# A change to a kernel

A Trainium2 kernel in raw Bass. Each change is traced through the code before it is run; then its result is given, and at the end why.

## The inputs

From the reference program:

~~~python
D_MODEL = 1024
BATCH = 1
SEQ = 2048
DEPTH = 1
DEC_BATCH = 8
DEC_SEQ = 8
PAST_LEN = 8192
PAGE_SIZE = 128
N_HEADS_A = 4
DK = 64
DV = 2 * DK
ROT = DK // 4
ROPE_THETA = 500000.0
A_WIDTH = N_HEADS_A * DV
QK_WIDTH = N_HEADS_A * 2 * DK
B_WIDTH = D_MODEL - A_WIDTH
N_GROUPS_B = 4
C_B = B_WIDTH // N_GROUPS_B
CHUNK = 128
IN_WIDTH = 2 * QK_WIDTH + A_WIDTH + 2 * B_WIDTH
N_EXPERT_GROUPS = 4
EXPERTS_PER_GROUP = 8
N_EXPERTS = N_EXPERT_GROUPS * EXPERTS_PER_GROUP
TOP_K = 2
D_EXPERT = 512
EXPERT_BLOCK = 128
Q_BLOCK = 128
EPS = 1e-6
NEG = -1e30
kernel_name = "hymba_diffattn_chunkgmlp_hmoe_step"
_drawn_inputs = setup_inputs
def setup_inputs(seed: int = 0) -> dict:
    key = jax.random.key(seed)
    ks = jax.random.split(key, 32)
    n_pages = PAST_LEN // PAGE_SIZE
    n_used = DEC_BATCH * n_pages
    n_pool = n_used + n_used // 4
    f32 = jnp.float32
    def nrm(k, shape, s):
        return jax.random.normal(k, shape, f32) * s
    def gain(k, shape):
        return 1.0 + 0.1 * jax.random.normal(k, shape, f32)
    page_table = jax.random.permutation(ks[4], n_pool)[:n_used].reshape(DEC_BATCH, n_pages).astype(jnp.int32)
    return {
        "x_prompt": nrm(ks[0], (BATCH, SEQ, D_MODEL), 1.0),
        "x_sample": nrm(ks[1], (DEC_BATCH, DEC_SEQ, D_MODEL), 1.0),
        "cache_k": nrm(ks[2], (DEPTH, n_pool, PAGE_SIZE, N_HEADS_A, 2, DK), 1.0),
        "cache_v": nrm(ks[3], (DEPTH, n_pool, PAGE_SIZE, N_HEADS_A, DV), 1.0),
        "page_table": page_table,
        "c_prompt": nrm(ks[5], (BATCH, D_MODEL), 1.0),
        "c_sample": nrm(ks[6], (DEC_BATCH, D_MODEL), 1.0),
        "w_ada": nrm(ks[7], (DEPTH, D_MODEL, 6 * D_MODEL), D_MODEL ** -0.5),
        "b_ada": nrm(ks[8], (DEPTH, 6 * D_MODEL), 0.02),
        "g_norm1": gain(ks[9], (DEPTH, D_MODEL)),
        "w_in": nrm(ks[10], (DEPTH, D_MODEL, IN_WIDTH), D_MODEL ** -0.5),
        "lam_p": nrm(ks[11], (DEPTH, 4, DK), 0.1),
        "g_attn": gain(ks[12], (DEPTH, N_HEADS_A, DV)),
        "g_v": gain(ks[13], (DEPTH, B_WIDTH)),
        "w_s": nrm(ks[14], (DEPTH, N_GROUPS_B, CHUNK, CHUNK), CHUNK ** -0.5),
        "b_s": gain(ks[15], (DEPTH, N_GROUPS_B, CHUNK)),
        "g_mlp": gain(ks[16], (DEPTH, B_WIDTH)),
        "w_out": nrm(ks[17], (DEPTH, D_MODEL, D_MODEL), D_MODEL ** -0.5),
        "g_norm2": gain(ks[18], (DEPTH, D_MODEL)),
        "w_router_g": nrm(ks[19], (DEPTH, D_MODEL, N_EXPERT_GROUPS), D_MODEL ** -0.5),
        "b_router_g": nrm(ks[20], (DEPTH, N_EXPERT_GROUPS), 0.01),
        "w_router_e": nrm(ks[21], (DEPTH, D_MODEL, N_EXPERTS), D_MODEL ** -0.5),
        "b_router_e": nrm(ks[22], (DEPTH, N_EXPERTS), 0.01),
        "w_exp_gate": nrm(ks[23], (DEPTH, N_EXPERTS, D_MODEL, D_EXPERT), D_MODEL ** -0.5),
        "w_exp_up": nrm(ks[24], (DEPTH, N_EXPERTS, D_MODEL, D_EXPERT), D_MODEL ** -0.5),
        "w_exp_down": nrm(ks[25], (DEPTH, N_EXPERTS, D_EXPERT, D_MODEL), D_EXPERT ** -0.5),
        "g_final": gain(ks[26], (D_MODEL,)),
    }
def setup_inputs(seed=0):
    import zlib
    import numpy as np
    out = dict(_drawn_inputs(seed))
    spreads = {}
    factors = {'b_router_g': 3.659, 'b_router_e': 4.988}
    for name, (base, spread) in spreads.items():
        noise = np.random.default_rng([zlib.crc32(name.encode()), seed]).standard_normal(out[name].shape)
        drawn = base * np.exp(spread * noise) if base else spread * noise
        out[name] = __import__('jax').numpy.asarray(drawn.astype(out[name].dtype))
    for name, factor in factors.items():
        out[name] = (out[name] * factor).astype(out[name].dtype)
    return out
~~~

## The kernel

This version passes the check below. Parts that the changes do not touch are left out, as marked.

~~~python
import math
from contextlib import ExitStack
import numpy as np
import concourse.bass as bass
from concourse import mybir
F32 = mybir.dt.float32
I32 = mybir.dt.int32
ALU = mybir.AluOpType
ACT = mybir.ActivationFunctionType
AX = mybir.AxisListType
ds = bass.ds
P = 128
D = 1024
KD = D // P
SEQ = 2048
NT = SEQ // P
DB, DQ = 8, 8
ST = DB * DQ
# ... lines 19 to 34 left out
NTOK = SEQ + ST
UNIT = 64
NU = (2 * NTOK + NE * (UNIT - 1)) // UNIT
# ... lines 38 to 43 stand in the diff
W_IN_ORDER = (4, 3, 0, 1, 2)
SURE_BLOCKS = -(-2 * NTOK // P // 2) * 2
MOD_SHIFT1, MOD_GAIN1, MOD_GATE1, MOD_SHIFT2, MOD_GAIN2, MOD_GATE2 = range(6)
def waited(eng, sem, value):
    if not isinstance(value, int) or value > 0:
        eng.wait_ge(sem, value)
def stage_semaphore(nc, used, name):
    used.append(nc.alloc_semaphore(name=name))
    return used[-1]
class Chain:
    def __init__(self, eng, sem, base=0):
        self.eng, self.sem, self.base, self.n = eng, sem, base, 0
    def step(self, ins):
        ins.then_inc(self.sem, 1)
        self.n += 1
    def wait(self):
        self.eng.wait_ge(self.sem, self.base + self.n)
# ... lines 61 to 63 left out
def modulation_inputs(nc, ctx, mem):
    def sb(name, shape):
        return ctx.enter_context(nc.sbuf_tensor(name, shape, F32))
    def sem(name):
# ... lines 68 to 79 stand in the diff
        "b_in": [sem(f"b_ada_in{r}") for r in range(ADA_RING)],
    }
def load_ada_chunk(sp, io, m, c):
    cols = slice(c * 512, (c + 1) * 512)
    r = c % ADA_RING
    sp.dma_start(m["w_ring"][r], io["w_ada"][0].rearrange("(k p) n -> p k n", p=P)[:, :, cols]).then_inc(m["w_in"][r], 16)
    sp.dma_start(m["b_rows"][0:32, r, :], io["b_ada"][:, cols].broadcast_to([32, 512])).then_inc(m["b_in"][r], 16)
def load_w_in(sp, io, mem, c):
    cols = slice(c * 512, (c + 1) * 512)
    sp.dma_start(mem["w_in"][:, :, cols], io["w_in"][0].rearrange("(k p) n -> p k n", p=P)[:, :, cols])\
        .then_inc(mem["w_in_loaded"][c], 16)
def modulation(nc, io, mod_dram, mem, m, small):
    with ExitStack() as ctx:
        def sb(name, shape, dt=F32):
            return ctx.enter_context(nc.sbuf_tensor(name, shape, dt))
        def sem(name):
# ... lines 96 to 107 stand in the diff
        ps_m = ctx.enter_context(nc.psum_tensor("mod_ps_m", [P, 2, 512], F32))
        ps_s = ctx.enter_context(nc.psum_tensor("mod_ps_s", [P, 2, 512], F32))
# ... lines 110 to 118 left out
        with nc.Block() as block:
            @block.sync
            def _(sp):
                sp.dma_start(c_rows[0:1, :], io["c_prompt"]).then_inc(c_in, 16)
                sp.dma_start(c_rows[1:NC9, :], io["c_sample"]).then_inc(c_in, 16)
# ... lines 124 to 131 stand in the diff
                    load_ada_chunk(sp, io, m, c)
                load_w_in(sp, io, mem, W_IN_ORDER[0])
            @block.tensor
            def _(pe):
                pe.wait_ge(silu_done, 1)
                for k in range(KD):
                    last = pe.transpose(ps_t[:, k, 0:NC9], c_silu[:, k * P:(k + 1) * P], ident[0:NC9, 0:NC9])
                last.then_inc(ct_done, 1)
                pe.wait_ge(ct_ready, 1)
                for c in range(CH + 1):
                    if c < CH:
# ... lines 143 to 145 left out
                        for k in range(KD):
                            g = 32 * (k % 4)
                            last = pe.matmul(ps_m[g:g + 32, c % 2, :], c_T[:, k, :], w_ring[c % ADA_RING][:, k, :],
                                             start=(k < 4), stop=(k >= KD - 4), skip_group_check=True)
                        last.then_inc(row_done, 1)
                    if c >= 1:
# ... lines 152 to 155 left out
                        pe.matmul(ps_s[0:ROWS, b, :], sel[:], m_row[:, b, :], start=True, stop=True).then_inc(spread_done, 1)
            @block.scalar
            def _(act):
# ... lines 159 to 161 left out
                for c in range(CH):
                    act.wait_ge(spread_ready, c + 1)
                    part, half = c // 2, c % 2
                    act.dma_start(mod_dram[part, :, half * 512:(half + 1) * 512], spread[:, c % 4, :]).then_inc(stored[c % 4], 16)
                for r in range(4):
                    act.wait_ge(stored[r], 16 * (CH // 4))
            @block.vector
            def _(dve):
                nc.vector.memset(c_T[:], 0.0).then_inc(zeroed, 1)
# ... lines 171 to 174 left out
                nc.vector.tensor_copy(c_T[:, :, 0:NC9], ps_t[:, :, 0:NC9]).then_inc(ct_ready, 1)
                for c in range(CH + 1):
                    if c < CH:
# ... lines 178 to 182 left out
                                                ALU.add).then_inc(row_ready, 1)
                    if c >= 1:
# ... lines 185 to 194 stand in the diff
                            nc.vector.tensor_copy(spread[:, j % 4, :], ps_s[0:ROWS, j % 2, :]).then_inc(spread_ready, 1)
def prompt_mod(dram, part):
    return dram["mod"][part, 0:1, :].broadcast_to([P, D])
def sample_mod(dram, part):
    return dram["mod"][part, 1:1 + ST, :]
def front(nc, io, out, dram, mem):
    with ExitStack() as ctx:
        def sb(name, shape, dt=F32):
            return ctx.enter_context(nc.sbuf_tensor(name, shape, dt))
        def sem(name):
            return stage_semaphore(nc, used, name)
        ident, used = mem["ident"], mem["used_semaphores"]
        w = mem["w_in"]
        kT, V = mem["kT"], mem["V"]
# ... lines 209 to 215 left out
        hT = sb("hT", [P, KD, P])
# ... lines 217 to 231 left out
        tr = ctx.enter_context(nc.psum_tensor("tr", [P, 8, P], F32))
        mix = ctx.enter_context(nc.psum_tensor("mix", [P, GB, P], F32))
        ZQ, ZK, ZV, ZU, ZG = range(5)
# ... lines 235 to 262 left out
        kT_ready = sem("kT_ready")
        obT_ready = sem("obT_ready")
        k_out = sem("k_out")
        v_out = sem("v_out")
        cv_out = sem("cv_out")
# ... lines 268 to 277 stand in the diff
            @block.sync
            def _(sp):
                sp.dma_start(gain[0:ST, :], sample_mod(dram, MOD_GAIN1)).then_inc(par_in, 16)
                sp.dma_start(shift[0:ST, :], sample_mod(dram, MOD_SHIFT1)).then_inc(par_in, 16)
                sp.dma_start(g_v[:], io["g_v"].broadcast_to([P, BW])).then_inc(par_in, 16)
                sp.dma_start(g_mlp[:], io["g_mlp"].broadcast_to([P, BW])).then_inc(par_in, 16)
# ... lines 284 to 290 stand in the diff
                        if p is None:
                            sp.dma_start(gain[:], prompt_mod(dram, MOD_GAIN1)).then_inc(par_p_in, 16)
                            sp.dma_start(shift[:], prompt_mod(dram, MOD_SHIFT1)).then_inc(par_p_in, 16)
                        sp.sem_inc(held_sp, 1)
                        sp.dma_start(x[:], io["x_prompt"][0, ds(nxt * P, P), :]).then_inc(x_in, 16)
                each_tile(sp, step)
            @block.gpsimd
            def _(pool):
                def step(n, p, R, last):
                    if p is not None:
                        pool.wait_ge(qk_ready, n + 1)
                        pool.sem_inc(held_pool, 1)
                        pool.dma_start(out["k_prompt"][ds(p * P, P), :], qk[:, QKW:2 * QKW]).then_inc(k_out, 16)
                        pool.wait_ge(v_ready, n + 1)
                        pool.sem_inc(held_pool, 1)
                        pool.dma_start(out["v_prompt"][ds(p * P, P), :], V[:, ds(p, 1), :]).then_inc(v_out, 16)
                        pool.wait_ge(qT_ready, n + 1)
                        pool.sem_inc(held_pool, 1)
                        pool.dma_start(dram["qT"][ds(p, 1)], qT[:]).then_inc(q_out, 16)
                        pool.wait_ge(obT_ready, n + 1)
                        pool.sem_inc(held_pool, 1)
                        pool.dma_start(dram["obT"][ds(p, 1)], obT[:]).then_inc(ob_out, 16)
                        pool.wait_ge(k_out, (n + 1) * 16)
                        pool.wait_ge(v_out, (n + 1) * 16)
                        pool.wait_ge(q_out, n * 16)
                        pool.wait_ge(ob_out, n * 16)
                    else:
                        pool.wait_ge(vn_ready, 1)
                        pool.dma_start(out["cv_sample"], vn[0:ST, :]).then_inc(cv_out, 16)
                        pool.wait_ge(qk_ready, 1)
                        pool.dma_start(out["k_sample"], qk[0:ST, QKW:2 * QKW]).then_inc(k_out, 16)
                        pool.wait_ge(v_ready, 1)
                        pool.dma_start(out["v_sample"], V_new[:]).then_inc(v_out, 16)
                        pool.wait_ge(cv_out, 16)
                        pool.wait_ge(k_out, 16)
                        pool.wait_ge(v_out, 16)
                each_tile(pool, step)
            @block.tensor
            def _(pe):
                def transpose_h(n, R):
                    pe.wait_ge(h_ready, n + 1)
                    for k in range(KD):
                        last = pe.transpose(z[:, ZQ + k // 4, (k % 4) * P:(k % 4) * P + R], h[0:R, k * P:(k + 1) * P],
                                            ident[0:R, 0:R])
# ... lines 335 to 340 stand in the diff
                            waited(pe, gv_ready, n)
                        if c == ZU:
                            waited(pe, u_ready, n)
                        if c == ZV:
                            waited(pe, v_ready, n)
                        if who == 0:
                            pe.wait_ge(mem["w_in_loaded"][c], 16)
                        for k in range(KD):
# ... lines 349 to 354 stand in the diff
                            for g in range(GB):
                                last = pe.matmul(mix[0:R, g, :], wsT[who][0:R, g, 0:R], vn[0:R, g * P:(g + 1) * P],
                                                 start=True, stop=True)
                            last.then_inc(mix_done, 1)
                    if not last_tile:
                        pe.wait_ge(qk_ready, n + 1)
# ... lines 361 to 366 stand in the diff
                    pe.wait_ge(ob_ready, n + 1)
                    for b in range(GB):
                        last = pe.transpose(mix[:, b, 0:R], ob[0:R, b * P:(b + 1) * P], ident[0:R, 0:R])
                    last.then_inc(obT_done, 1)
# ... lines 371 to 373 left out
            def _(act):
# ... lines 375 to 378 left out
                def hT_copy(n, R):
                    act.wait_ge(hT_done, n + 1)
                    nc.scalar.activation(hT[:, :, 0:R],
                                         z[:, ZQ:ZQ + 2, :].rearrange("p a (b r) -> p (a b) r", r=P)[:, :, 0:R],
                                         ACT.Copy).then_inc(hT_ready, 1)
                def step(n, p, R, last):
                    act.wait_ge(z_done[ZG], n + 1)
                    nc.scalar.activation(gv[0:R, :], z[0:R, ZG, :], ACT.Gelu_apprx_tanh).then_inc(gv_ready, 1)
                    act.wait_ge(z_done[ZU], n + 1)
                    waited(act, ob_ready, n)
                    nc.scalar.activation(u[0:R, :], z[0:R, ZU, :], ACT.Gelu_apprx_tanh).then_inc(u_ready, 1)
                    root(gv_ss, gv_std, n, R, 0, GB, P)
                    act.wait_ge(z_done[ZK], n + 1)
                    waited(act, qkT_done, n)
                    waited(act, k_out, 16 * n)
                    nc.scalar.activation(qk[0:R, :], z[0:R, ZQ:ZQ + 2, :].rearrange("p a b -> p (a b)"),
                                         ACT.Copy).then_inc(qk_copied, 1)
                    if not last:
                        root(x_ss, x_std, n + 1, P, 4, 1, D)
                    act.wait_ge(z_done[ZV], n + 1)
                    act.sem_inc(held_act, 1)
                    dst = V_new[:] if p is None else V[:, ds(p, 1), :]
                    nc.scalar.activation(dst, z[0:R, ZV, :], ACT.Copy).then_inc(v_ready, 1)
                    root(ob_ss, ob_std, n, R, 16, GB, P)
                    if not last:
                        hT_copy(n + 1, P)
                    act.wait_ge(qkT_done, n + 1)
# ... lines 406 to 417 stand in the diff
            LINKS = 14
            @block.vector
            def _(dve):
                v = nc.vector
                def norm_x(n, R, chain):
                    dve.wait_ge(x_in, 16 * (n + 1))
                    if isinstance(n, int) and n == 1:
# ... lines 425 to 432 left out
                def group_norm(src, dst, gains, R, s, ss, std, done, n, chain):
# ... lines 434 to 440 left out
                    v.tensor_tensor(dst[0:R, :], sq[0:R, :], gains[0:R, :], ALU.mult).then_inc(done, 1)
                def step(n, p, R, last):
                    who = int(p is not None)
                    chain = Chain(dve, own, n * LINKS + 2)
# ... lines 445 to 450 stand in the diff
                    tab = rope_at(n, R)
                    chain.step(v.tensor_tensor(r1[0:R], zz[:, :, 0:hr].unsqueeze(2).to_broadcast([R, 16, 2, hr]),
                                               tab(0), ALU.mult))
                    chain.link(v.tensor_tensor(r2[0:R], zz[:, :, hr:ROT].unsqueeze(2).to_broadcast([R, 16, 2, hr]),
                                               tab(1), ALU.mult))
# ... lines 456 to 461 stand in the diff
                    dve.wait_ge(mix_done, n + 1)
                    dve.wait_ge(u_ready, n + 1)
                    waited(dve, obT_done, n)
                    for g in range(GB):
                        chain.step(v.scalar_tensor_tensor(out=u[0:R, g * P:(g + 1) * P], in0=mix[0:R, g, :],
                                                          scalar=bs[who][0:R, g:g + 1], in1=u[0:R, g * P:(g + 1) * P],
                                                          op0=ALU.add, op1=ALU.mult))
# ... lines 469 to 478 stand in the diff
def constants():
    f = np.float32
    inv = (f(500000.0) ** (-np.arange(0, ROT, 2, dtype=f) / f(ROT))).astype(f)
    pos = np.zeros((NT + 1, P), f)
    pos[0, :ST] = PAST + np.arange(ST) % DQ
    pos[1:] = np.arange(SEQ).reshape(NT, P)
# ... lines 485 to 489 left out
    sel = np.zeros((P, 1 + ST), f)
    for j in range(4):
        sel[32 * j, 0] = 1
        sel[32 * j + 1 + s // DQ, 1 + s] = 1
# ... lines 494 to 506 left out
    return {
# ... lines 508 to 511 left out
        "c_sel": sel,
# ... lines 513 to 520 left out
        "c_tok": (np.arange(P)[:, None] + np.array([SEQ] + [P * i for i in range(NT)])[None, :]).astype(f),
# ... lines 522 to 538 left out
def attention_order():
    steps, heads = DB * STEPS, NT * H
# ... lines 541 to 588 left out
def attention(nc, io, dram, mem):
    with ExitStack() as ctx:
        def sb(name, shape, dt=F32):
            return ctx.enter_context(nc.sbuf_tensor(name, shape, dt))
        def sem(name):
            return stage_semaphore(nc, mem["used_semaphores"], name)
# ... lines 595 to 597 left out
        NG = NT // 4
# ... lines 599 to 601 left out
        ident = mem["ident"]
        kT, V = mem["kT"], mem["V"]
# ... lines 604 to 691 left out
        def wait_turned(eng, *what):
            m = turn_at[what]
            eng.wait_ge(bank_turned[m % BANKS], m // BANKS + 1)
        def wait_bank_free(eng, *what):
            m = turn_at[what]
            waited(eng, bank_kept[m % BANKS], m // BANKS)
        def wait_kept(eng, *what):
            m = turn_at[what]
            eng.wait_ge(bank_kept[m % BANKS], m // BANKS + 1)
# ... lines 701 to 708 left out
        head_of = [g for g in range(NT * H) for _ in range(chunks(g))]
        def pages(eng, cache, layout, ring, n, u, arrived):
            for j in range(PS):
                page = eng.value_load(table[0:1, ds(n * PS + j, 1)], min_val=0, max_val=cache.shape[1] - 1)
                eng.dma_start(ring[:, u, j, :], cache[0, ds(page, 1)].rearrange(layout)).then_inc(arrived[u], 16)
        with nc.Block() as block:
            @block.sync
            def _(sp):
# ... lines 717 to 726 left out
                def load_q(i):
                    waited(sp, c_done, chunk_at(4 * (i - 1)) if i >= 2 else 0)
                    sp.dma_start(q[:, i % 2], dram["qT"][i]).then_inc(q_in[i % 2], 16)
                def store_o(i):
                    sp.wait_ge(po_kept, 4 * (i + 1))
                    sp.dma_start(dram["o"][i], o[:, i % 2, :]).then_inc(o_out[i % 2], 16)
# ... lines 733 to 736 left out
                for what, *where in order:
                    if what == "load_k":
                        load_k(*where)
                    elif what == "load_q":
                        load_q(*where)
                    elif what == "store_o":
# ... lines 743 to 745 left out
                for u in range(2):
                    sp.wait_ge(o_out[u], 16 * (NT // 2))
# ... lines 748 to 756 left out
            def _(pe):
                pe.wait_ge(q_made, 2)
                for b in range(DB):
                    for h in range(H):
                        last = pe.matmul(ps_s[32 * h:32 * h + 32, b * ST:(b + 1) * ST], q_all[:, b, h, :], kT_new[:, h, :],
                                         start=True, stop=True, skip_group_check=True)
                last.then_inc(new_done, 1)
                pe.wait_ge(e_new, DB)
                for b in range(DB):
                    last = pe.transpose(ps_pT_new[0:ST, b, :], probs_new[:, b, :], ident[:])
                last.then_inc(pT_new_done, 1)
                pe.wait_ge(pT_new_kept, 1)
                for b in range(DB):
                    for h in range(H):
                        last = pe.matmul(ps_o_new[32 * h:32 * h + 32, b, :], pT_new[:, b, 32 * h:32 * h + 32],
                                         V_new[:, h * DV:(h + 1) * DV], start=True, stop=True, skip_group_check=True)
                last.then_inc(pv_new, 1)
                pe.wait_ge(o_new_kept, 1)
                def turn_k(n, h):
# ... lines 776 to 778 left out
                    for j in range(PS):
                        last = pe.transpose(turned("turn_k", n, h)[:, j * P:(j + 1) * P],
                                            k_ring[:, n % K_RING, j, h * P:(h + 1) * P], ident[:])
# ... lines 782 to 1038 left out
def project(nc, io, dram, mem):
    with ExitStack() as ctx:
        def sb(name, shape, dt=F32):
            return ctx.enter_context(nc.sbuf_tensor(name, shape, dt))
        def sem(name):
            return ctx.enter_context(nc.semaphore(name))
        NR = NEG_G + NE
        T = NT + 1
        ident, eps = mem["ident"], mem["eps"]
# ... lines 1048 to 1102 left out
        with nc.Block() as block:
            @block.sync
            def _(sp):
                def load(k):
                    u = k % 2
                    if k:
                        if k >= 3:
                            sp.wait_ge(o_used, k - 2)
                        sp.dma_start(o[:, u, :], dram["o"][k - 1]).then_inc(o_in[u], 16)
                        if k >= 3:
                            sp.wait_ge(w_done, k - 1)
                        sp.dma_start(obT[:, u], dram["obT"][k - 1]).then_inc(ob_in[u], 16)
# ... lines 1115 to 1118 left out
                sp.dma_start(g_attn[:], io["g_attn"].rearrange("o h e -> o (h e)").broadcast_to([P, AW])).then_inc(gains_in, 16)
                for half in range(2):
                    cols = slice(half * 512, (half + 1) * 512)
                    sp.dma_start(w_out[:, :, cols], io["w_out"][0].rearrange("(k p) n -> p k n", p=P)[:, :, cols])\
                        .then_inc(w_out_in[half], 16)
                load(0)
                for dst, part in ((gate1, MOD_GATE1), (gain2, MOD_GAIN2), (shift2, MOD_SHIFT2)):
                    sp.dma_start(dst[0:ST, 0, :], sample_mod(dram, part)).then_inc(mods_in, 16)
                    sp.dma_start(dst[:, 1, :], prompt_mod(dram, part)).then_inc(mods_in, 16)
                load(1)
                sp.dma_start(b_r[:, 0:NEG_G], io["b_router_g"].broadcast_to([P, NEG_G])).then_inc(router_in, 16)
                sp.dma_start(b_r[:, NEG_G:], io["b_router_e"].broadcast_to([P, NE])).then_inc(router_in, 16)
# ... lines 1131 to 1136 left out
            def _(pool):
                nc.gpsimd.memset(zeros[:], 0.0).then_inc(zeroed, 1)
                pool.wait_ge(zeroed, 1)
                for k in range(T):
# ... lines 1141 to 1147 left out
                    pool.dma_start(dram["x2"][at, :], x2[0:R, u, :]).then_inc(x2_out[u], 16)
                    pool.wait_ge(h2_ready, k + 1)
                    pool.dma_start(dram["h2"][at, :], h2[0:R, u, :]).then_inc(h2_out[u], 16)
# ... lines 1151 to 1155 left out
            def _(pe):
# ... lines 1157 to 1163 left out
                def mix(k, half):
                    u, R = k % 2, rows(k)
                    if k == 0:
                        pe.wait_ge(w_out_in[half], 16)
# ... lines 1168 to 1292 left out
def routing(nc, io, mem, r):
    with ExitStack() as ctx:
        def sb(name, shape, dt=F32):
            return ctx.enter_context(nc.sbuf_tensor(name, shape, dt))
        def sem(name):
            return ctx.enter_context(nc.semaphore(name))
# ... lines 1299 to 1302 left out
        before = sb("before", [P, P])
# ... lines 1304 to 1329 left out
        late = sb("rt_late", [P, 2, T])
# ... lines 1331 to 1336 left out
        half = sb("rt_half", [P, 1])
# ... lines 1338 to 1497 left out
def experts(nc, io, dram, mem, r):
    with ExitStack() as ctx:
        def sb(name, shape, dt=F32):
            return ctx.enter_context(nc.sbuf_tensor(name, shape, dt))
        def sem(name):
            return ctx.enter_context(nc.semaphore(name))
        ident = mem["ident"]
# ... lines 1505 to 1547 left out
        with nc.Block() as block:
            @block.sync
            def _(sp):
# ... lines 1551 to 1571 left out
                def store_y(b, u):
                    sp.wait_ge(y_kept, b + 1)
                    sp.sem_inc(held_sp, 1)
                    sp.dma_start(dram["y"][ds(b * P, P), :], y[:, u, :]).then_inc(y_out[u], 16)
                def step(b, u, i):
                    load_g(b)
                    load_u(b)
                    if not isinstance(b, int) or b >= 3:
                        store_y(b - 3, 1 - u)
                    if not isinstance(b, int) or b >= 1:
                        load_d(b - 1)
# ... lines 1583 to 1602 left out
            def _(pe):
# ... lines 1604 to 1608 left out
                def wide(n, w):
                    for k in range(KD):
                        for s in range(2):
                            rows = slice(UNIT * s, UNIT * (s + 1))
                            last = pe.matmul(ps_gu[rows, n, :], xT[:, k, rows], w[:, s, k, :],
                                             start=(k == 0), stop=(k == KD - 1), skip_group_check=True)
# ... lines 1615 to 1623 left out
                def turn_h(b):
                    pe.wait_ge(hh_ready, b + 1)
                    for k in range(KF):
                        last = pe.transpose(ps_h[:, k, :], hh[:, k * P:(k + 1) * P], ident[:])
                    last.then_inc(hT_done, 1)
                def down(b, u, i):
# ... lines 1630 to 1633 left out
                    for half in range(2):
                        for k in range(KF):
                            for s in range(2):
                                rows = slice(UNIT * s, UNIT * (s + 1))
                                last = pe.matmul(ps_y[rows, half, :], hT[:, k, rows], wd[:, s, k, half * 512:(half + 1) * 512],
                                                 start=(k == 0), stop=(k == KF - 1), skip_group_check=True)
                    last.then_inc(y_done, 1)
                def step(b, u, i):
                    gate_up(b, u, i)
                    turn_x(b + 1, 1 - u, i + u)
                    if not (isinstance(b, int) and b == 0):
                        down(b - 1, 1 - u, i + u - 1)
                    turn_h(b)
# ... lines 1647 to 1649 left out
            def _(act):
# ... lines 1651 to 1661 left out
                def step(b, u, i):
                    silu(b)
                    keep_x(b + 1)
                    if not (isinstance(b, int) and b == 0):
                        keep_y(b - 1, 1 - u, i + u - 1)
# ... lines 1667 to 1670 left out
                def step(b, u, i):
                    waited(dve, hT_done, b)
                    dve.wait_ge(up_done, b + 1)
                    dve.wait_ge(sg_ready, b + 1)
                    nc.vector.tensor_tensor(hh[:], ps_gu[:, 1, :], sg[:], ALU.mult).then_inc(hh_ready, 1)
                    dve.wait_ge(hT_done, b + 1)
                    nc.vector.tensor_copy(hT[:], ps_h[:]).then_inc(hT_kept, 1)
                each_block(dve, step, lambda pairs: None)
def combine(nc, io, out, dram, mem, r):
    with ExitStack() as ctx:
        def sb(name, shape, dt=F32):
            return ctx.enter_context(nc.sbuf_tensor(name, shape, dt))
        def sem(name):
            return ctx.enter_context(nc.semaphore(name))
# ... lines 1685 to 1695 left out
        held_sp, held_pool, held_act, held_dve = (sem(f"c_held_{e}") for e in ("sp", "pool", "act", "dve"))
# ... lines 1697 to 1706 left out
        def each_tile(eng, step):
            for n in range(RING):
                step(n, n, 0)
            with eng.Fori(1, NT // RING - 1) as i:
                for u in range(RING):
                    step(RING * i + u, u, i)
            for n in range(NT - RING, NT + 1):
                step(n, n % RING, n // RING)
        def is_sample(n):
            return isinstance(n, int) and n == NT
        with nc.Block() as block:
            @block.sync
            def _(sp):
                sp.dma_start(gate2[:, 0, :], prompt_mod(dram, MOD_GATE2)).then_inc(par_in, 16)
                sp.dma_start(gate2[0:ST, 1, :], sample_mod(dram, MOD_GATE2)).then_inc(par_in, 16)
                sp.dma_start(g_final[:], io["g_final"].rearrange("(o d) -> o d", o=1).broadcast_to([P, D])).then_inc(par_in, 16)
                def load(n, u, i):
                    waited(sp, out_ready, n - RING + 1)
                    sp.sem_inc(held_sp, 1)
                    if is_sample(n):
                        sp.dma_start(x[0:ST, u, :], dram["x2"][SEQ:NTOK, :]).then_inc(x_in[u], 16)
                    else:
                        sp.dma_start(x[:, u, :], dram["x2"][ds(n * P, P), :]).then_inc(x_in[u], 16)
                each_tile(sp, load)
            @block.gpsimd
            def _(pool):
                def gather(n, u, i):
# ... lines 1734 to 1736 left out
                    for k, dst in ((0, ya), (1, yb)):
# ... lines 1738 to 1741 left out
                        pool.indirect_dma_start(dst[:, u, :], None, dram["y"][:, :],
# ... lines 1743 to 1745 left out
            def _(act):
# ... lines 1747 to 1766 left out
                def step(n, u, i):
                    if not is_sample(n):
                        scale(n + 1, (u + 1) % RING, i + (u == RING - 1))
                    root(n, u)
                    if not (isinstance(n, int) and n == 0):
                        store(n - 1, (u - 1) % RING)
                scale(0, 0, 0)
                each_tile(act, step)
                store(NT, 0)
                for u in range(RING):
                    act.wait_ge(stored[u], 16 * (NT // RING + (u == 0)))
            @block.vector
            def _(dve):
# ... lines 1780 to 1798 left out
                def step(n, u, i):
                    c = Chain(dve, own, (LINKS + 1) * n - (0 if isinstance(n, int) and n == 0 else 1))
                    mix(n, u, i, c)
                    if not (isinstance(n, int) and n == 0):
                        finish(n - 1, (u - 1) % RING, i - (u == 0), c)
                dve.wait_ge(par_in, 48)
                each_tile(dve, step)
                finish(NT, 0, NT // RING, Chain(dve, own, (LINKS + 1) * (NT + 1) - 1))
def small_inputs(nc, ctx, mem):
    def sb(name, shape):
        return ctx.enter_context(nc.sbuf_tensor(name, shape, F32))
# ... lines 1810 to 1817 left out
def load_small(nc, eng, io, mem, w):
    def load(dst, src):
        eng.dma_start(dst, src).then_inc(w["in"], 16)
# ... lines 1821 to 1828 left out
    load(w["lam_rows"][:], io["lam_p"].broadcast_to([P, 4, DK]))
    load(mem["rope"][:], io["c_rope"])
def setup(nc, mem, w):
    with ExitStack() as ctx:
        def sb(name, shape, dt=F32):
            return ctx.enter_context(nc.sbuf_tensor(name, shape, dt))
        def sem(name):
            return stage_semaphore(nc, mem["used_semaphores"], name)
        ident = mem["ident"]
# ... lines 1838 to 1851 left out
        with nc.Block() as block:
# ... lines 1853 to 1878 left out
            def _(pe):
                pe.wait_ge(masked, 1 + GB)
                for g in range(GB):
                    pe.transpose(pt[:, g, :], ws[:, g, :], ident[:])
                    last = pe.transpose(pts[0:ST, g * ST:(g + 1) * ST], ws_s[:, g, :], ident[0:ST, 0:ST])
                last.then_inc(turned, 1)
def program(nc, io, out):
    def scratch(name, shape):
        return nc.dram_tensor(name, shape, F32).ap()
    dram = {
        "mod": scratch("scratch_mod", [6, 1 + ST, D]),
        "qT": scratch("scratch_qT", [NT, P, H, P]),
        "o": scratch("scratch_o", [NT, P, AW]),
        "obT": scratch("scratch_obT", [NT, P, GB, P]),
# ... lines 1893 to 1896 left out
    with ExitStack() as ctx:
        def sb(name, shape, dt=F32, ctx=ctx):
            return ctx.enter_context(nc.sbuf_tensor(name, shape, dt))
        ident = sb("ident", [P, P])
        mem = {
            "ident": ident,
            "eps": sb("eps", [P, 1]),
            "lam": sb("lam", [P, 1]),
            "lg": sb("router_logits", [P, NT + 1, NEG_G + NE]),
            "w_in_loaded": [ctx.enter_context(nc.semaphore(f"w_in_loaded{c}")) for c in range(INW // 512)],
# ... lines 1907 to 1910 left out
        with ExitStack() as attn:
            mem["kT"] = sb("kT", [P, H, SEQ], ctx=attn)
            mem["V"] = sb("V", [P, NT, AW], ctx=attn)
# ... lines 1914 to 1916 left out
            with ExitStack() as proj:
                mem["w_in"] = sb("w_in_sb", [P, KD, INW], ctx=proj)
                mem["rope"] = sb("rope", [P, NT + 1, 2, 2, ROT // 2], ctx=proj)
                mem["wsT_p"] = sb("wsT_p", [P, GB, P], ctx=proj)
# ... lines 1921 to 1926 stand in the diff
                    modulation(nc, io, dram["mod"], mem, m, small)
                    setup(nc, mem, small)
                front(nc, io, out, dram, mem)
            attention(nc, io, dram, mem)
        nc.clear_and_free_semaphores(mem["used_semaphores"])
        nc.all_engine_barrier()
        project(nc, io, dram, mem)
        routed = {
            "gate": sb("gate_weights", [P, 2, NT + 1]),
            "dest": sb("dest_rows", [P, 2, NT + 1], I32),
# ... lines 1937 to 1942 left out
        experts(nc, io, dram, mem, routed)
        combine(nc, io, out, dram, mem, routed)
_INS = ["x_prompt", "x_sample", "cache_k", "cache_v", "page_table", "c_prompt", "c_sample", "w_ada", "b_ada", "g_norm1",
        "w_in", "lam_p", "g_attn", "g_v", "w_s", "b_s", "g_mlp", "w_out", "g_norm2", "w_router_g", "b_router_g",
        "w_router_e", "b_router_e", "w_exp_gate", "w_exp_up", "w_exp_down", "g_final"]
_OUTS = {
    "y_prompt": ((SEQ, D), (1, SEQ, D)),
    "y_sample": ((ST, D), (DB, DQ, D)),
    "k_prompt": ((SEQ, QKW), (1, 1, SEQ, H, 2, DK)),
    "v_prompt": ((SEQ, AW), (1, 1, SEQ, H, DV)),
# ... lines 1953 to 1964 left out
    io, out = {}, {}
    for name, a in arrays.items():
        io[name] = nc.dram_tensor(name, a.shape, _mybir.dt.from_np(a.dtype), kind="ExternalInput").ap()
# ... lines 1968 to 1972 left out
~~~

## The check

Each version is built for the chip and then run in the instruction-level simulator with its race detector on. The run must end, and the outputs must be finite and agree with the reference within bounds. A version can fail by a data race, a semaphore race, a deadlock, NaN or inf, wrong values, a read of memory that it has not written, or a refusal by the build. The simulator fills memory that was never written with NaN and refuses most reads of bytes that still belong to an earlier tile.

## Change 1, to the kernel above

~~~diff
--- before.py
+++ after.py
@@ -38,6 +38,8 @@
 NPAIR = -(-NU // 4)
 NB = 2 * NPAIR
 ADA_RING = 4
+ADA_FIRST = 4
+ADA_LATE = 12 - ADA_FIRST
 PS = 4
 STEPS = NPG // PS
 K_RING, V_RING = 2, 3
@@ -68,12 +70,11 @@
         return stage_semaphore(nc, mem["used_semaphores"], name)
     return {
         "c_rows": sb("c_rows", [1 + DB, D]),
-        "sel": sb("sel", [P, 1 + ST]),
         "w_ring": [x.rearrange("p (k n) -> p k n", k=KD)
                    for place in (mem["kT"][:].rearrange("p h t -> p (h t)"), mem["V"][:].rearrange("p t e -> p (t e)"))
                    for x in (place[:, 0:KD * 512], place[:, KD * 512:])],
         "b_rows": sb("b_ada_rows", [P, ADA_RING, 512]),
-        "gains": sb("mod_gains", [1 + ST, 2, D]),
+        "gains": sb("mod_gains", [1 + ST, D]),
         "c_in": sem("c_in"),
         "g_in": sem("mod_g_in"),
         "w_in": [sem(f"w_ada_in{r}") for r in range(ADA_RING)],
@@ -96,12 +97,11 @@
             return stage_semaphore(nc, mem["used_semaphores"], name)
         NC9 = 1 + DB
         ROWS = 1 + ST
-        CH = 6 * D // 512
-        ident, sel = mem["ident"], m["sel"]
+        CH = ADA_FIRST
+        ident, sel, c_T = mem["ident"], mem["sel"], mem["c_T"]
         c_rows, w_ring, b_rows, gains = m["c_rows"], m["w_ring"], m["b_rows"], m["gains"]
         c_in, g_in, w_in, b_in = m["c_in"], m["g_in"], m["w_in"], m["b_in"]
         c_silu = sb("c_silu", [NC9, D])
-        c_T = sb("c_T", [P, KD, 32])
         m_row = sb("mod_row", [P, 2, 512])
         spread = sb("mod_spread", [ROWS, 4, 512])
         ps_t = ctx.enter_context(nc.psum_tensor("mod_ps_t", [P, KD, 16], F32))
@@ -124,8 +124,7 @@
                 sp.dma_start(ident[:], io["c_ident"]).then_inc(c_in, 16)
                 sp.dma_start(sel[:], io["c_sel"]).then_inc(c_in, 16)
                 load_ada_chunk(sp, io, m, 0)
-                sp.dma_start(gains[:, 0, :], io["g_norm1"].broadcast_to([ROWS, D])).then_inc(g_in, 16)
-                sp.dma_start(gains[:, 1, :], io["g_norm2"].broadcast_to([ROWS, D])).then_inc(g_in, 16)
+                sp.dma_start(gains[:], io["g_norm1"].broadcast_to([ROWS, D])).then_inc(g_in, 16)
                 for c in range(1, CH):
                     waited(sp, row_done, c - ADA_RING + 1)
                     waited(sp, row_ready, c - ADA_RING + 1)
@@ -185,10 +184,10 @@
                         j = c - 1
                         part, half = j // 2, j % 2
                         dve.wait_ge(spread_done, j + 1)
-                        dve.wait_ge(g_in, 32)
+                        dve.wait_ge(g_in, 16)
                         waited(dve, stored[j % 4], 16 * (j // 4))
-                        if part in (MOD_GAIN1, MOD_GAIN2):
-                            g = gains[:, part // 3, half * 512:(half + 1) * 512]
+                        if part == MOD_GAIN1:
+                            g = gains[:, half * 512:(half + 1) * 512]
                             nc.vector.scalar_tensor_tensor(out=spread[:, j % 4, :], in0=ps_s[0:ROWS, j % 2, :], scalar=1.0,
                                                            in1=g, op0=ALU.add, op1=ALU.mult).then_inc(spread_ready, 1)
                         else:
@@ -268,10 +267,31 @@
         q_out = sem("q_out")
         ob_out = sem("ob_out")
         own = sem("front_dve_own")
+        ROWS = 1 + ST
+        UPPER = SEQ // 2
+        w_late = V[:, NT // 2:, :]
+        b_late = kT[:, 0, UPPER:UPPER + 512]
+        late_row = kT[:, 0, UPPER + 512:]
+        late_out = kT[0:ROWS, 1, UPPER:].rearrange("p (a n) -> p a n", a=2)
+        g_late = kT[0:ROWS, 2, UPPER:]
+        ps_row = tr[:, 0:4, :].rearrange("p b t -> p (b t)")
+        ps_spread = tr[0:ROWS, 4:8, :].rearrange("p b t -> p (b t)")
+        late_w_in = sem("late_w_in")
+        late_b_in = sem("late_b_in")
+        late_g_in = sem("late_g_in")
+        late_zeroed = sem("late_zeroed")
+        late_row_done = sem("late_row_done")
+        late_row_ready = sem("late_row_ready")
+        late_spread_done = sem("late_spread_done")
+        late_spread_ready = sem("late_spread_ready")
+        late_stored = [sem("late_stored0"), sem("late_stored1")]
+        def late(p):
+            return p if isinstance(p, int) and p < ADA_LATE else None
         def each_tile(eng, step):
             step(0, None, ST, False)
-            step(1, 0, P, False)
-            with eng.Fori(1, NT - 1) as p:
+            for p in range(ADA_LATE):
+                step(p + 1, p, P, False)
+            with eng.Fori(ADA_LATE, NT - 1) as p:
                 step(p + 1, p, P, False)
             step(NT, NT - 1, P, True)
         with nc.Block() as block:
@@ -284,7 +304,19 @@
                 sp.dma_start(x[0:ST, :], io["x_sample"].rearrange("b q d -> (b q) d")).then_inc(x_in, 16)
                 for c in W_IN_ORDER[1:]:
                     load_w_in(sp, io, mem, c)
+                sp.dma_start(g_late, io["g_norm2"].broadcast_to([ROWS, D])).then_inc(late_g_in, 16)
+                sp.wait_ge(late_zeroed, 2)
+                def load_late(j):
+                    cols = slice((ADA_FIRST + j) * 512, (ADA_FIRST + j + 1) * 512)
+                    waited(sp, late_row_done, j)
+                    sp.dma_start(w_late, io["w_ada"][0].rearrange("(k p) n -> p k n", p=P)[:, :, cols]).then_inc(late_w_in, 16)
+                    waited(sp, late_row_ready, j)
+                    sp.dma_start(b_late[0:32], io["b_ada"][:, cols].broadcast_to([32, 512])).then_inc(late_b_in, 16)
                 def step(n, p, R, last):
+                    if p is None:
+                        load_late(0)
+                    elif late(p) is not None and p + 1 < ADA_LATE:
+                        load_late(p + 1)
                     if not last:
                         sp.wait_ge(h_ready, n + 1)
                         nxt = 0 if p is None else p + 1
@@ -335,6 +367,7 @@
                     last.then_inc(hT_done, 1)
                 def step(n, p, R, last_tile):
                     who = int(p is not None)
+                    j = late(p)
                     pe.wait_ge(hT_ready, n + 1)
                     for c in (ZG, ZU, ZQ, ZK, ZV):
                         if c == ZG:
@@ -349,6 +382,17 @@
                             last = pe.matmul(z[0:R, c, :], hT[:, k, 0:R], w[:, k, c * 512:(c + 1) * 512],
                                              start=(k == 0), stop=(k == KD - 1))
                         last.then_inc(z_done[c], 1)
+                        if c == ZG and j is not None:
+                            pe.wait_ge(late_w_in, 16 * (j + 1))
+                            pe.wait_ge(kT_ready, n)
+                            for k in range(KD):
+                                g = 32 * (k % 4)
+                                last = pe.matmul(ps_row[g:g + 32, :], mem["c_T"][:, k, :], w_late[:, k, :],
+                                                 start=(k < 4), stop=(k >= KD - 4), skip_group_check=True)
+                            last.then_inc(late_row_done, 1)
+                        if c == ZQ and j is not None:
+                            pe.wait_ge(late_row_ready, j + 1)
+                            pe.matmul(ps_spread, mem["sel"][:], late_row, start=True, stop=True).then_inc(late_spread_done, 1)
                         if c == ZK:
                             pe.wait_ge(vn_ready, n + 1)
                             waited(pe, obT_ready, n)
@@ -361,6 +405,8 @@
                         transpose_h(n + 1, P)
                     pe.wait_ge(qk_ready, n + 1)
                     waited(pe, kT_ready, n)
+                    if j is not None:
+                        pe.wait_ge(late_spread_ready, j + 1)
                     for b in range(8):
                         last = pe.transpose(tr[:, b, 0:R], qk[0:R, b * P:(b + 1) * P], ident[0:R, 0:R])
                     last.then_inc(qkT_done, 1)
@@ -406,12 +452,20 @@
                     waited(act, q_out, 16 * (n - 1))
                     nc.scalar.activation((qT_new if p is None else qT)[:, :, 0:R], tr[:, 0:4, 0:R],
                                          ACT.Copy).then_inc(qT_ready, 1)
+                    if p is not None and late(p) is None:
+                        for place in range(2):
+                            act.wait_ge(late_stored[place], 16 * (ADA_LATE // 2))
                     dst = kT_new[:] if p is None else kT[:, :, ds(p * P, P)]
                     nc.scalar.activation(dst, tr[:, 4:8, 0:R], ACT.Copy).then_inc(kT_ready, 1)
                     act.wait_ge(obT_done, n + 1)
                     waited(act, ob_out, 16 * (n - 1))
                     nc.scalar.activation((obT_new if p is None else obT)[:, :, 0:R], mix[:, :, 0:R],
                                          ACT.Copy).then_inc(obT_ready, 1)
+                    if late(p) is not None:
+                        part, half = (ADA_FIRST + p) // 2, p % 2
+                        act.wait_ge(late_spread_ready, p + 1)
+                        act.dma_start(dram["mod"][part, :, half * 512:(half + 1) * 512], late_out[:, p % 2, :])\
+                            .then_inc(late_stored[p % 2], 16)
                 root(x_ss, x_std, 0, ST, 4, 1, D)
                 hT_copy(0, ST)
                 each_tile(act, step)
@@ -445,6 +499,8 @@
                     waited(dve, cv_out, 16 if not isinstance(n, int) or n else 0)
                     dve.wait_ge(gv_ready, n + 1)
                     group_norm(gv, vn, g_v, R, 0, gv_ss, gv_std, vn_ready, n, chain)
+                    if late(p) is not None:
+                        add_late_bias(p)
                     dve.wait_ge(qk_copied, n + 1)
                     zz = qk[0:R, :].rearrange("p (m d) -> p m d", d=DK)
                     hr = ROT // 2
@@ -456,6 +512,8 @@
                     v.tensor_tensor(qk[0:R, :].rearrange("p (m d) -> p m d", d=DK)[:, :, 0:ROT],
                                     r1[0:R].rearrange("p m t j -> p m (t j)"), r2[0:R].rearrange("p m t j -> p m (t j)"),
                                     ALU.add).then_inc(qk_ready, 1)
+                    if late(p) is not None:
+                        keep_late(p)
                     if not last:
                         dve.wait_ge(hT_done, n + 1)
                         norm_x(n + 1, P, chain)
@@ -469,10 +527,29 @@
                     chain.wait()
                     group_norm(u, ob, g_mlp, R, 16, ob_ss, ob_std, ob_ready, n, chain)
                     assert chain.n == (LINKS if not last else LINKS - 2), chain.n
+                def add_late_bias(j):
+                    dve.wait_ge(late_row_done, j + 1)
+                    dve.wait_ge(late_b_in, 16 * (j + 1))
+                    waited(dve, late_spread_done, j)
+                    v.tensor_tensor(late_row, ps_row, b_late, ALU.add).then_inc(late_row_ready, 1)
+                def keep_late(j):
+                    part, half = (ADA_FIRST + j) // 2, j % 2
+                    dve.wait_ge(late_spread_done, j + 1)
+                    waited(dve, late_stored[j % 2], 16 * (j // 2))
+                    if part == MOD_GAIN2:
+                        dve.wait_ge(late_g_in, 16)
+                        v.scalar_tensor_tensor(out=late_out[:, j % 2, :], in0=ps_spread, scalar=1.0,
+                                               in1=g_late[:, half * 512:(half + 1) * 512], op0=ALU.add, op1=ALU.mult)\
+                            .then_inc(late_spread_ready, 1)
+                    else:
+                        v.tensor_copy(late_out[:, j % 2, :], ps_spread).then_inc(late_spread_ready, 1)
                 def rope_at(n, R):
                     t = mem["rope"]
                     src = t[0:R, ds(n, 1)].rearrange("p o a t j -> p (o a) t j")
                     return lambda a: src[:, a].unsqueeze(1).to_broadcast([R, 16, 2, ROT // 2])
+                v.memset(b_late[32:P // 2], 0.0).then_inc(late_zeroed, 1)
+                v.memset(b_late[P // 2:P], 0.0).then_inc(late_zeroed, 1)
+                dve.wait_ge(late_zeroed, 2)
                 dve.wait_ge(par_in, 64)
                 norm_x(0, ST, Chain(dve, own, 0))
                 each_tile(dve, step)
@@ -1921,6 +1998,8 @@
                 mem["wsT_s"] = sb("wsT_s", [ST, GB, ST], ctx=proj)
                 mem["bs_p"] = sb("bs_p", [P, GB], ctx=proj)
                 mem["bs_s"] = sb("bs_s", [ST, GB], ctx=proj)
+                mem["sel"] = sb("sel", [P, 1 + ST], ctx=proj)
+                mem["c_T"] = sb("c_T", [P, KD, 32], ctx=proj)
                 with ExitStack() as first:
                     m = modulation_inputs(nc, first, mem)
                     small = small_inputs(nc, first, mem)
~~~

### Trace

1. Hunks in order.
- Constants: `ADA_FIRST = 4`, `ADA_LATE = 8`.
- `modulation_inputs`: `sel` leaves `m`; `gains` becomes [65, D].
- `modulation`: `CH = 4`; `sel` and `c_T` come from `mem`; one gains load, so `g_in` waits for 16; the gain test is for `MOD_GAIN1` only.
- `front` names: `w_late` in the upper half of `V`; `b_late`, `late_row`, `late_out`, `g_late` in `kT` columns 1024 to 2047; `ps_row` and `ps_spread` in `tr`; ten late semaphores; `each_tile` unrolls p = 0..7.
- SP: `g_late` load, `late_zeroed` wait, `load_late`.
- PE: row matmul after ZG, spread matmul after ZQ, a wait before the `tr` transposes.
- ACT: wait on `late_stored`, then store of `late_out`.
- DVE: `add_late_bias`, `keep_late`, two memsets.
- `program`: `sel` and `c_T` allocated in `proj`.

2. Does the early stage still produce all that `front` reads? Chunks 0..3 give parts 0 and 1, which are `MOD_SHIFT1` and `MOD_GAIN1`; `front` loads only those. Stores use `c % 4`, so each `stored[r]` receives 16, and `16 * (CH // 4)` is 16. The ring waits for c = 1..3 have values at most 0 and are skipped. `g_in` receives 16 and is awaited at 16. Closed.

3. Are `sel` and `c_T` alive and written under the new names? Both live in `proj`, which encloses `front`. `sel[:]` is loaded by SP and `c_T` is filled by `memset(c_T[:], 0.0)` and the copy, all in the modulation block, before `front`'s block. Stationary shapes are [128, 32] and [128, 65]. Closed.

4. Space. `sel` takes 260 bytes and `c_T` 1024 bytes, now persisting through `front`; `gains` shrinks by 4096. The full `front` list is left out, so a total cannot be formed; growth is small.

5. Do the aliases have the right sizes? `V[:, 8:, :]` is [128, 8, 512], the shape of the `w_ada` chunk view. `b_late` is columns 1024..1535 of head 0, `late_row` 1536..2047. `late_out` is 1024 columns of head 1 as 2 x 512, `g_late` 1024 of head 2. Tiles p = 0..7 write V slots 0..7 and kT columns below 1024, so no ordinary write meets these while the late work is live.

6. What happens at p = 8, the first upper tile? The V write waits `z_done[ZV] >= 10`. PE's last `w_late` read, at j = 7, precedes that matmul on its queue; the Trainium skill's tensor-engine page says matmuls complete in program order. The kT write waits `qkT_done` at 10. PE's spread read of `late_row` is earlier; DVE's `g_late` and `ps_spread` reads are covered by PE's `late_spread_ready >= 8`. DMA reads of `late_out` are covered by both `late_stored` waits at `16 * (8 // 2)` = 64: j = 0, 2, 4, 6 and 1, 3, 5, 7 give four stores each. Every later tile repeats a satisfied wait.

7. Are all 128 rows of the bias defined? DMA writes rows 0..31; memsets write 32..63 and 64..127. DVE waits `late_zeroed` for 2, then `late_b_in` for 16(j+1). The four row matmul groups write partitions 0, 32, 64 and 96 onward, 32 each, so `ps_row` is complete. Each quadrant gets one start at k < 4 and one accumulation at k + 4. No unwritten byte is read.

8. Can a DMA be refilled too early? `load_late(j)` waits `late_row_done >= j` before w and `late_row_ready >= j` before b. At j = 1 that is after PE consumed w 0 and DVE consumed b 0. The last call is j = 7, issued in p = 6. PE waits for 16(j+1), and DMA j+1 is issued only after PE passed that wait and finished, so increments never mix. The same holds for `late_b_in`.

9. PSUM: z has 5 banks, `tr` 2, `mix` 1. `ps_row` is the first bank of `tr`, `ps_spread` the second. Does ACT still read `tr` when the row matmul starts? `pe.wait_ge(kT_ready, n)` follows the second ACT copy of step n-1; the first copy precedes it on a FIFO queue. DVE reads `ps_row` before `late_row_ready`, while PE uses other banks. The spread matmul goes to the other bank. PE's transposes wait `late_spread_ready >= j + 1`, which itself follows DVE's read of `ps_row` in program order and `late_row_ready`. No bank is shared at one time.

10. `late_row` reuse: the write at j waits `late_spread_done >= j`. `late_out[:, j % 2]` at j = 2 waits `late_stored[0] >= 16`; at j = 7, `late_stored[1] >= 48`. ACT stores after `late_spread_ready >= p + 1`. Closed on both sides, and one store per semaphore is outstanding.

11. Is there a waiting cycle? Trip p = 0, n = 1. PE does ZG, then needs w 0 (issued in SP's step 0) and `kT_ready >= 1` from ACT step 0, whose `qkT_done` PE already issued. PE does ZU and ZQ, then waits `late_row_ready >= 1`. DVE needs `gv_ready`, the ACT root after U, then `late_row_done`; both ZG and ZU are issued already. `late_b_in` 0 is also from step 0. The bias add therefore comes free before ZK, which ACT's qk copy needs.

12. SP in that trip waits `late_row_done >= 1` and `late_row_ready >= 1` before issuing the next x. DVE needs that x only in `norm_x(2)`, after `add_late_bias(0)` and `keep_late(0)`. `keep_late` needs the spread matmul, which PE issues before ZK. ACT's store is last in its step and gates only j + 2. p = 7 is alike without a further load. At p = 8 onward `late(p)` is None and only ACT's wait, for stores it has already issued, stays. No cycle.

13. Values: chunk 4 + j has part (4 + j) // 2, half j % 2. j = 4 and 5 give part 4 = `MOD_GAIN2`, using matching halves of `g_norm2`, after `late_g_in`. Parts 2..5 are all stored; the first reader is `project`, after ACT's waits and the barrier. Each DVE instruction has at most one PSUM tensor input, and SBUF operands start at partition 0.

14. Unrolling: n and p become ints for p = 1..7; the printed waits accept ints as for tile 0. The DVE chain gains no links, so its `LINKS` assertion is undisturbed. The number of semaphores alive through attention is not printed in full; ten are added.

15. Weighing: the riskiest new access is the reuse of kT's upper half at p = 8 against the last stores from `late_out`; the 64-count waits close it. No fault was found; what remains is the unseen space and semaphore totals. The forecast is a pass.

Verdict before the run: it passes the check (chance of passing: 85 in 100).

### Result

The version passed the check. It also gave the right result on a Trainium2 chip.

## Why change 1 passed

A near version failed with a data race:

~~~text
RaceCondition: Single-core race (core 0)
WRITE(kT) without proper synchronization with prior op READ(kT) that updates late_stored0 to 64, but this WRITE only waited on late_stored0 >= 48. The prior op is SDMA packets on HWDGE queue of Activation (qActDynamicHW) engines 0,1,2,3,4,5,6,7,8,9,10,11,12 (#32 on engine 0).
Prior Instruction I-1729 : ACT DMACopy wait:S[late_spread_ready]>=7 out=[dt.float32@scratch_mod_set+332800:[[1024, 65], [1, 512]]] in=[dt.float32@kT_set+3072:[[8192, 65], [1, 512]]] queue=qActDynamicHW mode=Copy oob_is_err=True cce_op=AluOpType.bypass single_packet=False ant_dge_precooked=True  update:S[late_stored0]+=16
[cut]
~~~

From that version to this one:

~~~diff
--- before.py
+++ after.py
@@ -453,4 +453,7 @@
                     nc.scalar.activation((qT_new if p is None else qT)[:, :, 0:R], tr[:, 0:4, 0:R],
                                          ACT.Copy).then_inc(qT_ready, 1)
+                    if p is not None and late(p) is None:
+                        for place in range(2):
+                            act.wait_ge(late_stored[place], 16 * (ADA_LATE // 2))
                     dst = kT_new[:] if p is None else kT[:, :, ds(p * P, P)]
                     nc.scalar.activation(dst, tr[:, 4:8, 0:R], ACT.Copy).then_inc(kT_ready, 1)
@@ -467,6 +470,4 @@
                 hT_copy(0, ST)
                 each_tile(act, step)
-                for place in range(2):
-                    act.wait_ge(late_stored[place], 16 * (ADA_LATE // 2))
             LINKS = 14
             @block.vector
~~~

The upper half of `kT` serves two purposes. `late_out` is `kT[0:ROWS, 1, UPPER:]`, and from p = 8 the ACT copy into `kT[:, :, ds(p * P, P)]` overwrites it. ACT issued the stores that read `late_out`, but queue order does not wait for a DMA to finish. The Trainium skill's DMA page says that only the full semaphore count shows completion.

The line that keeps this right is `act.wait_ge(late_stored[place], 16 * (ADA_LATE // 2))`. It stands before the `kT` copy under `if p is not None and late(p) is None`. Each semaphore gets four stores, so the wait is for 64.

The near version had the same wait only after `each_tile(act, step)`, when the upper tiles were already written. Its message names I-1729, a store that waits `late_spread_ready` >= 7. That is j = 6, part 5, half 0: offset 332800 is 5 * 65 * 1024, and the source offset 3072 is head 1, column 1024. The store raises `late_stored0` to 64. The `kT` write had only 48 behind it, likely through DVE's `waited(dve, late_stored[j % 2], 16 * (j // 2))` at j = 6. The writer is cut from the message. It is likely the ACT copy at p = 8, the first to reach that column.

The rule comes from the message and the skill page.

The trace in hindsight. The forecast was right, and step 6 decided it: it counts four stores per semaphore and finds the 64 wait before the upper `kT` write. Step 15 names the same access as the riskiest.

Step 13 is false in "SBUF operands start at partition 0": the two memsets start at partitions 32 and 64. Both are single-operand writes, so its conclusion stands.

Step 12 is false in "gates only j + 2" as a statement about the stores: every store also counts toward the 64 awaited before the `kT` copy at p = 8, as step 6 says. No cycle follows.

Steps 4 and 14 left the space and semaphore totals open because lines were left out. The result settles both: the build accepted them.

To carry over. When a late stage borrows part of a buffer that a loop later fills, check that the first overwriting instruction waits for the full completion count of every DMA still reading the borrowed bytes. A wait after the loop does not protect them, nor, when the overwriting instruction is a compute instruction, does issue from the same engine's queue.
